# A change to a kernel

A Trainium2 kernel in Tile. Each change is traced through the code before it is run; then its result is given, and at the end why.

## The inputs

From the reference program:

~~~python
D_MODEL = 2048
BATCH = 1
SEQ = 512
DEPTH = 2
GRID_W = 64
CTX_LEN = 256
EPS = 1e-6
CHUNK = 128
A_WIDTH = D_MODEL // 2
A_GROUPS = 8
A_GROUP_DIM = A_WIDTH // A_GROUPS
B_HEADS = 8
B_QK_DIM = 64
B_V_DIM = 2 * B_QK_DIM
B_QK_WIDTH = B_HEADS * 2 * B_QK_DIM
B_WIDTH = B_HEADS * B_V_DIM
Q_BLOCK = 128
ROPE_BASE = 10000.0
C_WIDTH = D_MODEL
C_CONV_W = 31
C_PAD = (C_CONV_W - 1) // 2
A_U_END = A_WIDTH
A_V_END = A_U_END + A_WIDTH
A_G_END = A_V_END + A_WIDTH
B_Q_END = A_G_END + B_QK_WIDTH
B_K_END = B_Q_END + B_QK_WIDTH
B_V_END = B_K_END + B_WIDTH
EVEN_IN = B_V_END + B_WIDTH
EVEN_MIX = A_WIDTH + B_WIDTH
ODD_IN = 3 * C_WIDTH
N_EVEN = (DEPTH + 1) // 2
N_ODD = DEPTH // 2
kernel_name = "hybrid_gmlp_diffattn_conformer_prefix_dit"
_first_inputs = setup_inputs
~~~

The reference program's inputs, by name, type and shape:

~~~text
x: float32 [1, 512, 2048]
c: float32 [1, 2048]
ctx: float32 [1, 256, 2048]
c_ctx: float32 [2048]
e_norm_g: float32 [1, 2048]
e_ada_w: float32 [1, 2048, 6144]
e_ada_b: float32 [1, 6144]
e_w_in: float32 [1, 2048, 7168]
e_a_vnorm_g: float32 [1, 1024]
e_a_ws: float32 [1, 8, 128, 128]
e_a_bs: float32 [1, 8, 128]
e_b_qnorm_g: float32 [1, 64]
e_b_knorm_g: float32 [1, 64]
e_b_lambda: float32 [1, 4, 64]
e_b_onorm_g: float32 [1, 128]
e_w_out: float32 [1, 2048, 2048]
o_norm_g: float32 [1, 2048]
o_ada_w: float32 [1, 2048, 6144]
o_ada_b: float32 [1, 6144]
o_w_in: float32 [1, 2048, 6144]
o_dw_w: float32 [1, 31, 2048]
o_dw_b: float32 [1, 2048]
o_ln_g: float32 [1, 2048]
o_ln_b: float32 [1, 2048]
o_w_out: float32 [1, 2048, 2048]
~~~

## The kernel

This version passes the check below. Parts that the changes do not touch are left out, as marked.

~~~python
import math
from contextlib import ExitStack
import numpy as np
import concourse.bass as bass
import concourse.tile as tile
from concourse import mybir
from concourse.masks import make_identity
from concourse._compat import with_exitstack
F32 = mybir.dt.float32
F32R = mybir.dt.float32r
AF = mybir.ActivationFunctionType
ALU = mybir.AluOpType
AX = mybir.AxisListType
PSUM = bass.MemoryType.PSUM
DRAM = bass.MemoryType.DRAM
P = 128
D = 2048
KT = D // P
T = 512
NT = T // P
TC = 256
NTC = TC // P
TA = T + TC
GRID_W = 64
EPS = 1e-6
H = 8
DH = 64
AW = 1024
TAPS = 31
PAD = 15
C_U, C_AV, C_AG, C_Q, C_K, C_BV, C_BG = 0, 1024, 2048, 3072, 4096, 5120, 6144
W_AHEAD = 100
E_AHEAD = 600
F0 = 2
F1 = 3
FP = 24
LAMBDA_INIT = 0.8 - 0.6 * math.exp(-0.3 * 0)
@with_exitstack
def hybrid_layers_kernel(
    ctx: ExitStack,
    tc: tile.TileContext,
    x, c, cx, c_ctx, e_norm_g, e_ada_w, e_ada_b, e_w_in, e_a_vnorm_g, e_a_ws, e_a_bs,
    e_b_qnorm_g, e_b_knorm_g, e_b_lambda, e_b_onorm_g, e_w_out, o_norm_g, o_ada_w, o_ada_b,
    o_w_in, o_dw_w, o_dw_b, o_ln_g, o_ln_b, o_w_out, rope_cos, rope_sin, out,
):
    nc = tc.nc
    V, A, G, PE, SP = nc.vector, nc.scalar, nc.gpsimd, nc.tensor, nc.sync
    x, cx, out = x[0], cx[0], out[0]
    e_ada_w, e_w_in, e_w_out = e_ada_w[0], e_w_in[0], e_w_out[0]
    o_ada_w, o_w_in, o_w_out = o_ada_w[0], o_w_in[0], o_w_out[0]
    uid = [0]
    def nm(s):
        uid[0] += 1
        return f"{s}_{uid[0]}"
    def mm(o, l, r, start, stop):
        return PE.matmul(o, l, r, start=start, stop=stop)
    cp = ctx.enter_context(tc.tile_pool(name="cp", bufs=1))
    wp = ctx.enter_context(tc.tile_pool(name="wp", bufs=2))
    hp = ctx.enter_context(tc.tile_pool(name="hp", bufs=33))
    dr = ctx.enter_context(tc.tile_pool(name="dr", bufs=1, space=DRAM))
    def htile(s, dt=F32R):
        return hp.tile([P, T], dt, tag="h", name=nm(s))
    def dscr(shape, s):
        return dr.tile(shape, F32, name=s, tag=s)
    x1_s = dscr([KT, P, T], "x1_s")
    ug_s = dscr([8, P, T], "ug_s")
    q_s = dscr([H, 2, P, T], "q_s")
    k_s = dscr([H, 2, P, TA], "k_s")
    v_s = dscr([H, 2, TA, P], "v_s")
    y_s = dscr([2, KT, P, T], "y_s")
    def load_raw(W, r0, nk, c0, ncols):
        raw = wp.tile([P, nk, ncols], F32, tag="raw", bufs=3, name=nm("raw"))
        SP.dma_start(raw, W[r0 : r0 + nk * P, c0 : c0 + ncols].rearrange("(k p) n -> p k n", p=P))
        return raw
    def load_w(W, r0, nk, c0, ncols, lo_eng=None):
        with tc.high_priority(offset=W_AHEAD):
            raw = load_raw(W, r0, nk, c0, ncols)
            hi = wp.tile([P, nk, ncols], F32R, tag="whi", name=nm("whi"))
            lo = wp.tile([P, nk, ncols], F32R, tag="wlo", name=nm("wlo"))
            A.copy(hi, raw)
            (lo_eng or V).tensor_tensor(lo, raw, hi.bitcast(F32), op=ALU.subtract)
        return hi, lo
    def split(hi, lo, src, hi_eng=None):
        if hi_eng is V:
            V.tensor_copy(hi, src)
        else:
            A.copy(hi, src)
        V.tensor_tensor(lo, src, hi.bitcast(F32), op=ALU.subtract)
    def t_group(W, c0, mov, pool, tag, ntile=4, nk=4, lo_eng=None, hook=None, prologue=None):
        ncols = ntile * P
        ps = [pool.tile([P, T], F32, tag=tag, name=nm("tg")) for _ in range(ntile)]
        for gi in range(KT // nk):
            hi, lo = load_w(W, gi * nk * P, nk, c0, ncols, lo_eng)
            for j in range(ntile):
                for k in range(nk):
                    kt = gi * nk + k
                    mh, ml = mov[kt]
                    wh, wl = hi[:, k, j * P : (j + 1) * P], lo[:, k, j * P : (j + 1) * P]
                    mm(ps[j], wh, mh, kt == 0, False)
                    mm(ps[j], wl, mh, False, False)
# ... lines 101 to 103 left out
        return ps
    def t_half_steps(W, c0, mov, ps, lo_eng=None, hook=None, parts=((0, T),), after=None):
        ws = []
        for pi, (t0, t1) in enumerate(parts):
            for gi in range(2):
                if pi == 0:
                    ws.append(load_w(W, gi * 8 * P, 8, c0, 2 * P, lo_eng[gi] if isinstance(lo_eng, tuple) else lo_eng))
                hi, lo = ws[gi]
                for i in range(16):
                    j, k = i // 8, i % 8
                    kt = gi * 8 + k
                    mh, ml = mov[kt]
                    wh, wl = hi[:, k, j * P : (j + 1) * P], lo[:, k, j * P : (j + 1) * P]
                    o_ = ps[j][:, t0:t1]
                    mm(o_, wh, mh[:, t0:t1], kt == 0, False)
                    mm(o_, wl, mh[:, t0:t1], False, False)
                    mm(o_, wh, ml[:, t0:t1], False, kt == KT - 1)
                if hook and pi == 0:
                    hook(gi)
                yield
            if after:
                after(pi, t0, t1)
    def t_half(W, c0, mov, ps, *args):
        for _ in t_half_steps(W, c0, mov, ps, *args):
            pass
        return ps
    def m_granule(ps, stat, hi, lo, kts, k0):
        for b, (mov, t0) in enumerate(stat):
            for kt in kts:
                sh_, sl_ = mov[kt]
                k = kt - k0
                mm(ps[b], sh_[:, t0 : t0 + P], hi[:, k, :], kt == 0, False)
                mm(ps[b], sh_[:, t0 : t0 + P], lo[:, k, :], False, False)
                mm(ps[b], sl_[:, t0 : t0 + P], hi[:, k, :], False, kt == KT - 1)
    def m_block(W, c0, stat, pool, tag, hook=None):
        ps = [pool.tile([P, 512], F32, tag=tag, name=nm("mb")) for _ in stat]
        for gi in range(KT // 4):
            hi, lo = load_w(W, gi * 512, 4, c0, 512)
            m_granule(ps, stat, hi, lo, range(4 * gi, 4 * gi + 4), 4 * gi)
            if hook:
                hook(gi)
        return ps
    ident = cp.tile([P, P], F32, name="ident")
    make_identity(nc, ident)
    ones = cp.tile([P, P], F32, name="ones")
    V.memset(ones, 1.0)
    onesn = cp.tile([P, P], F32, name="onesn")
    V.memset(onesn, 1.0 / D)
    sel4 = cp.tile([P, 4], F32, name="sel4")
    V.tensor_copy(sel4, ident[:, 0:P:32])
    mhalf = cp.tile([P, 1], F32, name="mhalf")
    V.memset(mhalf, -0.5)
    def rstd_cols(dst, src, scale, tmp):
        n = dst.shape[1]
        V.tensor_scalar(tmp, src, scale, EPS, op0=ALU.mult, op1=ALU.add)
        G.tensor_tensor(dst, tmp, mhalf[:, 0:1].broadcast_to([P, n]), op=ALU.pow)
    def spread_cols(dst_ps, col, diag):
        n = col.shape[1]
        V.tensor_tensor(
            diag.rearrange("p (t q) -> p t q", q=P),
            ident.unsqueeze(1).broadcast_to([P, n, P]),
            col.unsqueeze(2).broadcast_to([P, n, P]),
            op=ALU.mult,
        )
        PE.matmul(dst_ps, ones, diag, start=True, stop=True)
    g1 = cp.tile([P, 96], F32, name="g1")
    g2 = cp.tile([P, 121], F32, name="g2")
    dwc = cp.tile([P, TAPS * KT], F32, name="dwc")
    cC, cCC, cEG, cEB = 0, 16, 32, 48
    cOG, cOB, cVG, cNG, cDB, cLG, cLB = 0, 16, 64, 72, 73, 89, 105
    e_b1 = cp.tile([P, KT], F32, name="e_b1")
    o_b1 = cp.tile([P, KT], F32, name="o_b1")
    gvh = cp.tile([P, 8], F32, name="gvh")
    gon = cp.tile([P, 1], F32, name="gon")
    gt1 = cp.tile([P, KT], F32, name="gt1")
    A2 = cp.tile([P, KT], F32, name="A2")
    sh2 = cp.tile([P, KT], F32, name="sh2")
    gt2 = cp.tile([P, KT], F32, name="gt2")
    sc_ = cp.tile([P, 2 * KT], F32, name="silu_c")
    lam = cp.tile([P, 1], F32, name="lam")
    nlam = cp.tile([P, 1], F32, name="nlam")
    ap_ = ctx.enter_context(tc.tile_pool(name="ap_", bufs=1))
    psM = ctx.enter_context(tc.tile_pool(name="psM", bufs=2, space=PSUM))
    p123 = ctx.enter_context(ExitStack())
    p12 = p123.enter_context(ExitStack())
    psA = p12.enter_context(tc.tile_pool(name="psA", bufs=6, space=PSUM))
    def zt(n=T):
        return psM.tile([P, n], F32, tag="m", name=nm("z"))
    p12a = p12.enter_context(ExitStack())
    rp = p12a.enter_context(tc.tile_pool(name="rp", bufs=1))
    hcp = p12a.enter_context(tc.tile_pool(name="hcp", bufs=18))
    tp = p12a.enter_context(tc.tile_pool(name="tp", bufs=2))
    def rows_view(v):
        n = 1
        for s in v.shape:
            n *= s
        names = [f"a{i}" for i in range(len(v.shape))]
        flat = v.rearrange(f"{' '.join(names)} -> ({' '.join(names)})") if len(names) > 1 else v
        return flat.rearrange("(r p) -> r p", p=P)
    rows1 = tp.tile([96, P], F32, tag="rows", name="rows1")
    for off, src in ((cC, c), (cCC, c_ctx), (cEG, e_norm_g), (cEB, e_ada_b)):
        rv = rows_view(src)
        SP.dma_start(rows1[off : off + rv.shape[0], :], rv)
    tpz = zt(96)
    PE.transpose(tpz, rows1, ident[:96, :96])
    V.tensor_copy(g1, tpz)
    S = rp.tile([P, KT, 32], F32, name="S")
    V.memset(S, 0.0)
    th = tp.tile([P, 2 * KT], F32, tag="small", name="th")
    A.activation(th, g1[:, cC : cC + 2 * KT], AF.Tanh, scale=0.5)
    V.scalar_tensor_tensor(sc_, th, 1.0, g1[:, cC : cC + 2 * KT], op0=ALU.add, op1=ALU.mult)
    V.tensor_scalar(sc_, sc_, 0.5, None, op0=ALU.mult)
    V.tensor_copy(S[:, :, 0:2], sc_.rearrange("p (v k) -> p k v", v=2))
    sel = rp.tile([P, 2], F32, name="sel")
    V.tensor_tensor(sel, ident[:, 0:2], ident[:, 32:34], op=ALU.add)
    V.tensor_tensor(sel, sel, ident[:, 64:66], op=ALU.add)
    V.tensor_tensor(sel, sel, ident[:, 96:98], op=ALU.add)
    V.tensor_scalar(e_b1, g1[:, cEB + KT : cEB + 2 * KT], 1.0, None, op0=ALU.add)
    xch = [[None] * 4 for _ in range(NT)]
    ssx = rp.tile([P, NT, 4], F32, name="ssx")
    ssc = rp.tile([P, NTC, 4], F32, name="ssc")
    for t in range(NT):
        for q in range(4):
# ... lines 227 to 229 left out
            junk = tp.tile([P, T], F32, tag="a", name=nm("junk"))
            A.activation(junk, xt, AF.Square, accum_out=ssx[:, t, q : q + 1])
    cch = [[None] * 4 for _ in range(NTC)]
    ada_ps = {}
    sets = [[2 * j, 2 * j + 1] for j in range(KT // 2)]
    def ada_load(j, q):
        k0, nk = sets[j][0], len(sets[j])
        nc_ = nk * P
        kq = 8 // nk
        if q >= KT // kq:
            return
        if q == KT // kq - 1:
            raw = ap_.tile([P, kq, 2 * nc_], F32, tag="acc", name=nm("raw"))
        else:
            raw = wp.tile([P, kq, 2 * nc_], F32, tag="raw", bufs=3, name=nm("raw"))
        for s, c0 in ((0, D), (1, 0)):
            last_ada[0] = SP.dma_start(
                raw[:, :, nc_ * s : nc_ * s + nc_],
                e_ada_w[q * kq * P : (q + 1) * kq * P, c0 + P * k0 : c0 + P * k0 + nc_].rearrange("(k p) n -> p k n", p=P),
            )
        if q == 0:
            ada_ps[j] = zt()
        for i in range(kq):
            g, kt = i % 4, q * kq + i
            PE.matmul(
                ada_ps[j][32 * g : 32 * g + 32, 0 : 2 * nc_], S[:, kt, :], raw[:, i, :],
                start=(kt < 4), stop=(kt >= KT - 4), skip_group_check=True,
            )
    last_ada = [None]
    rsx = rp.tile([P, NT], F32, name="rsx")
    rsc = rp.tile([P, NTC], F32, name="rsc")
    tmpx = rp.tile([P, NT], F32, name="tmpx")
    V.reduce_sum(tmpx, ssx, axis=AX.X)
    rstd_cols(rsx, tmpx, 1.0 / D, tmpx)
    diag = tp.tile([P, T], F32, tag="a", name="diagx")
    rbz = zt()
    spread_cols(rbz, rsx, diag)
    rb = rp.tile([P, T], F32, name="rb")
    V.tensor_copy(rb, rbz)
    def load_ctx():
        for t in range(NTC):
            for q in range(4):
                ct = hcp.tile([P, T], F32, tag="hc", name=nm("cx"))
                SP.dma_start(ct, cx[t * P : (t + 1) * P, q * 512 : (q + 1) * 512])
                cch[t][q] = ct
                junk = tp.tile([P, T], F32, tag="a", name=nm("junk"))
                A.activation(junk, ct, AF.Square, accum_out=ssc[:, t, q : q + 1])
        tmpc = rp.tile([P, NTC], F32, name="tmpc")
        V.reduce_sum(tmpc, ssc, axis=AX.X)
        rstd_cols(rsc, tmpc, 1.0 / D, tmpc)
        for q in range(4):
            for t in range(NTC):
                V.tensor_scalar(cch[t][q], cch[t][q], rsc[:, t : t + 1], None, op0=ALU.mult)
    xn = [None] * KT
    def make_xn(kt):
        z = psA.tile([P, T], F32, tag="m", name=nm("xz"))
        for t in range(NT):
            PE.transpose(z[:, t * P : (t + 1) * P], xch[t][kt // 4][:, (kt % 4) * P : (kt % 4 + 1) * P], ident)
        xn[kt] = htile("xn", F32)
        V.tensor_tensor(xn[kt], z, rb, op=ALU.mult)
    for kt in range(KT):
        make_xn(kt)
    hm = [None] * KT
    hcm = [None] * KT
    def make_h(kt, Acol, shcol):
        hf = tp.tile([P, T], F32, tag="c", name=nm("hf"))
        A.activation(hf, xn[kt], AF.Identity, bias=shcol[:, 0:1], scale=Acol[:, 0:1])
        hi, lo = htile("hhi"), htile("hlo")
        split(hi, lo, hf, V)
        hm[kt] = (hi, lo)
    def make_hc(kt, Acol, shcol):
        z = zt(TC)
        for t in range(NTC):
            PE.transpose(z[:, t * P : (t + 1) * P], cch[t][kt // 4][:, (kt % 4) * P : (kt % 4 + 1) * P], ident)
        hcf = tp.tile([P, TC], F32, tag="d", name=nm("hcf"))
        A.activation(hcf, z, AF.Identity, bias=shcol[:, 1:2], scale=Acol[:, 1:2])
        hc = hcp.tile([P, 2, TC], F32R, tag="hc", name=nm("hc"))
        split(hc[:, 0, :], hc[:, 1, :], hcf, V)
        hcm[kt] = (hc[:, 0, :], hc[:, 1, :])
    lat = lambda: [(hm, t * P) for t in range(NT)]
    both = lambda: [(hm, t * P) for t in range(NT)] + [(hcm, t * P) for t in range(NTC)]
    k0ps = [psA.tile([P, 512], F32, tag="m", name=nm("mb")) for _ in range(NT + NTC)]
    with tc.manual_schedule(engines={mybir.EngineType.PE, mybir.EngineType.SP}):
        wks = {0: load_w(e_w_in, 0, 4, C_K, 512)}
        for q in range(4):
            ada_load(0, q)
        work = []
        NS = len(sets)
        for j in range(NS):
            nk = len(sets[j])
            pc = tp.tile([P, T], F32, tag="b", name=nm("pc"))
            A.copy(pc[:, 0 : 2 * nk * P], ada_ps[j][:, 0 : 2 * nk * P])
            zc = zt(8)
            for i in range(2 * nk):
                PE.matmul(zc[:, 2 * i : 2 * i + 2], pc[:, i * P : (i + 1) * P], sel, start=True, stop=True)
            cols = []
            for i, kt in enumerate(sets[j]):
                Ac = tp.tile([P, 2], F32, tag="Ac", bufs=6, name=nm("Ac"))
                sh = tp.tile([P, 2], F32, tag="shc", bufs=6, name=nm("shc"))
                V.tensor_scalar(Ac, zc[:, 2 * i : 2 * i + 2], e_b1[:, kt : kt + 1], g1[:, cEG + kt : cEG + kt + 1], op0=ALU.add, op1=ALU.mult)
                V.tensor_scalar(sh, zc[:, 2 * (nk + i) : 2 * (nk + i) + 2], g1[:, cEB + kt : cEB + kt + 1], None, op0=ALU.add)
                cols.append((Ac, sh))
            for kt, (Ac, sh) in zip(sets[j], cols):
                make_h(kt, Ac, sh)
            hcs = [lambda kt=kt, c=c: make_hc(kt, *c) for kt, c in zip(sets[j], cols)]
            mg = lambda b, st, kt: m_granule([k0ps[b]], [st], *wks[kt // 4], (kt,), 4 * (kt // 4))
            lats = [lambda b=b, kt=kt: mg(b, lat()[b], kt) for kt in sets[j] for b in range(NT)]
            ctxs = [lambda b=b, kt=kt: mg(NT + b, (hcm, b * P), kt) for kt in sets[j] for b in range(NTC)]
            if j == 0:
                work += lats
                now = hcs + ctxs
            elif j == NS - 1:
                now = lats + hcs + ctxs
            else:
                now = hcs[:1] + lats[:2] + hcs[1:] + lats[2:] + ctxs
            for q in range(4):
                if j + 1 < NS:
                    ada_load(j + 1, q)
                    if j == 0 and q == 3:
                        load_ctx()
                    if q == 2 and sets[j][-1] % 4 == 3 and sets[j][-1] < KT - 1:
                        wks[sets[j][-1] // 4 + 1] = load_w(e_w_in, (sets[j][-1] + 1) * P, 4, C_K, 512)
                n = (0, 3, 3, 2)[q] if j == 0 else 3 + q % 2
                if j and q == 3:
                    work += now
                for f in work[:n]:
                    f()
                del work[:n]
# ... lines 358 to 361 left out
    with tc.issue_after(last_ada[0].ins):
        cos_t = tp.tile([P, NT, DH], F32, tag="a", name="cos_t")
        sin_t = tp.tile([P, NT, DH], F32, tag="b", name="sin_t")
# ... lines 365 to 367 left out
        for i, gsrc in enumerate((e_b_qnorm_g, e_b_knorm_g)):
            gb = rp.tile([P, DH], F32, name=f"gb{i}")
# ... lines 370 to 372 left out
            gr = rp.tile([P, DH], F32, name=f"gr{i}")
# ... lines 374 to 377 left out
            CG = rp.tile([P, NT, DH], F32, name=f"CG{i}")
            SG = rp.tile([P, NT, DH], F32, name=f"SG{i}")
            V.tensor_tensor(CG, cos_t, gb.unsqueeze(1).broadcast_to([P, NT, DH]), op=ALU.mult)
            V.tensor_tensor(SG, sin_t, gr.unsqueeze(1).broadcast_to([P, NT, DH]), op=ALU.mult)
            gains.append(gb)
            CGs.append(CG)
            SGs.append(SG)
    ada_jobs = []
    for W, c0, kind in ((e_ada_w, 2 * D, 0), (o_ada_w, D, 1), (o_ada_w, 0, 2), (o_ada_w, 2 * D, 3)):
        for jt in range(KT):
            ada_jobs.append((W, c0, kind, jt))
    ada_state = {"i": 0, "acc": None}
    def ada_step(zalloc, n=1):
        for _ in range(n):
            if ada_state["i"] >= len(ada_jobs):
                return
            W, c0, kind, jt = ada_jobs[ada_state["i"]]
            ada_state["i"] += 1
            raw = load_raw(W, jt * P, 1, c0, D)[:, 0, :]
            if jt == 0:
                ada_state["acc"] = ap_.tile([P, D], F32, tag="acc", name=nm("acc"))
# ... lines 399 to 401 left out
            if jt == KT - 1:
                acc = ada_state["acc"]
                z = zalloc(T)
                for g in range(4):
                    PE.matmul(
                        z[32 * g : 32 * g + 32, :], ones[:, 0:32], acc[:, g * T : (g + 1) * T],
                        start=True, stop=True, skip_group_check=True,
                    )
                A.copy(acc[:, 0:T], z)
                z = zalloc(KT)
                for i in range(4):
                    PE.matmul(z[:, 4 * i : 4 * i + 4], acc[:, i * P : (i + 1) * P], sel4, start=True, stop=True)
                z = z.rearrange("p (i g) -> p g i", g=4)
                v4 = lambda a: a.rearrange("p (g i) -> p g i", i=4)
# ... lines 416 to 420 left out
                elif kind == 2:
                    V.tensor_tensor(v4(sh2), z, v4(g2[:, cOB : cOB + KT]), op=ALU.add)
                else:
                    V.tensor_tensor(v4(gt2), z, v4(g2[:, cOB + 2 * KT : cOB + 3 * KT]), op=ALU.add)
                    V.tensor_scalar(gt2, gt2, 0.25, None, op0=ALU.mult)
    def qk_post(ps, which, tt, half, tok0, dst, rope):
        sq = tp.tile([P, 512], F32, tag="a", name=nm("sq"))
        A.activation(sq, ps, AF.Square)
        ms = tp.tile([P, 8], F32, tag="ms", bufs=4, name=nm("ms"))
        rs = tp.tile([P, 8], F32, tag="rs", bufs=4, name=nm("rs"))
        V.reduce_sum(ms, sq.rearrange("p (g d) -> p g d", d=DH), axis=AX.X)
        rstd_cols(rs, ms, 1.0 / DH, ms)
        tn = tp.tile([P, 512], F32, tag="b", name=nm("tn"))
        g3 = lambda a: a.rearrange("p (g d) -> p g d", d=DH)
        V.tensor_tensor(g3(tn), g3(ps), rs.unsqueeze(2).broadcast_to([P, 8, DH]), op=ALU.mult)
        r = tp.tile([P, 512], F32, tag="c", name=nm("rot"))
        if rope:
            CG, SG = CGs[which], SGs[which]
            g5 = lambda a: a.rearrange("p (g a b d) -> p (g a) b d", g=8, a=2, b=2)
            s5 = SG[:, tt, :].rearrange("p (a b d) -> p a b d", a=2, b=2)
            t5 = lambda a, b: a.rearrange("p (g a b d) -> p g a b d", g=8, a=2, b=2)[:, :, :, b, :]
            for b in range(2):
                V.tensor_tensor(
                    t5(r, b), t5(tn, 1 - b),
                    s5[:, :, b, :].unsqueeze(1).broadcast_to([P, 8, 2, 16]),
                    op=ALU.mult,
                )
            V.tensor_tensor(g3(tn), g3(tn), CG[:, tt, :].unsqueeze(1).broadcast_to([P, 8, DH]), op=ALU.mult)
            V.tensor_tensor(r, r, tn, op=ALU.add)
        else:
            V.tensor_tensor(g3(r), g3(tn), gains[which].unsqueeze(1).broadcast_to([P, 8, DH]), op=ALU.mult)
        z = zt()
        for i in range(4):
            PE.transpose(z[:, i * P : (i + 1) * P], r[:, i * P : (i + 1) * P], ident)
        hi = tp.tile([P, 4, P], F32R, tag="hi", name=nm("qkhi"))
        lo = tp.tile([P, 4, P], F32R, tag="lo", name=nm("qklo"))
        split(hi, lo, z.rearrange("p (a b) -> p a b", b=P))
        for s, tl in ((0, hi), (1, lo)):
            SP.dma_start(
                dst[4 * half : 4 * half + 4, s, :, tok0 : tok0 + P].rearrange("h p t -> p h t"), tl.bitcast(F32)
            )
    def v_post(ps, half, tok0):
        hi = tp.tile([P, 4, P], F32R, tag="hi", name=nm("vhi"))
        lo = tp.tile([P, 4, P], F32R, tag="lo", name=nm("vlo"))
        split(hi, lo, ps.rearrange("p (a b) -> p a b", b=P))
        for s, tl in ((0, hi), (1, lo)):
            SP.dma_start(
                v_s[4 * half : 4 * half + 4, s, tok0 : tok0 + P, :].rearrange("h t d -> t h d"), tl.bitcast(F32)
            )
    def k_done(ps, half):
        for b in range(NT + NTC):
            qk_post(ps[b], 1, b, half, b * P, k_s, b < NT)
    def v_done(ps, half):
        for b in range(NT + NTC):
            v_post(ps[b], half, b * P)
    def q_done(ps, half):
        for b in range(NT):
            qk_post(ps[b], 0, b, half, b * P, q_s, True)
    hook = lambda gi: ada_step(zt, 1)
    hook2 = lambda gi: ada_step(zt, 2)
    k_done(k0ps, 0)
    ps = m_block(e_w_in, C_BV, both(), psA, "m", hook)
    v_done(ps, 0)
    with tc.issue_after(last_ada[0].ins):
        rows2 = tp.tile([121, P], F32, tag="rows", name="rows2")
        for off, src in ((cOG, o_norm_g), (cOB, o_ada_b), (cVG, e_a_vnorm_g), (cNG, e_b_onorm_g), (cDB, o_dw_b), (cLG, o_ln_g), (cLB, o_ln_b)):
            rv = rows_view(src)
            SP.dma_start(rows2[off : off + rv.shape[0], :], rv)
        tpz2 = zt(121)
        PE.transpose(tpz2, rows2, ident[:121, :121])
        V.tensor_copy(g2, tpz2)
        dwz = zt(TAPS * KT)
        dwv = o_dw_w.rearrange("l t (k p) -> (l t k) p", p=P)
        for i in range(4):
            r = tp.tile([124, P], F32, tag="rows", name=nm("dwr"))
            SP.dma_start(r, dwv[i * 124 : (i + 1) * 124, :])
            PE.transpose(dwz[:, i * 124 : (i + 1) * 124], r, ident[:124, :124])
        V.tensor_scalar(dwc, dwz, 0.5, None, op0=ALU.mult)
        V.tensor_scalar(o_b1, g2[:, cOB + KT : cOB + 2 * KT], 1.0, None, op0=ALU.add)
        V.tensor_scalar(gvh, g2[:, cVG : cVG + 8], 0.5, None, op0=ALU.mult)
        V.tensor_scalar(gon, g2[:, cNG : cNG + 1], 0.5 * (1.0 - LAMBDA_INIT), None, op0=ALU.mult)
        lv = tp.tile([P, 4, DH], F32, tag="a", name="lv")
        SP.dma_start(lv, e_b_lambda[0].partition_broadcast(P))
        lp = tp.tile([P, 2, DH], F32, tag="b", name="lp")
        ls = tp.tile([P, 2], F32, tag="small", name="ls")
        lv4 = lv.rearrange("p (a b) d -> p a b d", b=2)
        V.tensor_tensor(lp, lv4[:, :, 0, :], lv4[:, :, 1, :], op=ALU.mult)
        V.reduce_sum(ls, lp, axis=AX.X)
        le = tp.tile([P, 2], F32, tag="small", name="le")
        A.activation(le, ls, AF.Exp)
        V.tensor_tensor(lam, le[:, 0:1], le[:, 1:2], op=ALU.subtract)
        V.tensor_scalar(lam, lam, LAMBDA_INIT, None, op0=ALU.add)
# ... lines 513 to 522 left out
    bp = p12b.enter_context(tc.tile_pool(name="bp", bufs=2))
    c2 = p12b.enter_context(tc.tile_pool(name="c2", bufs=1))
    bsb = c2.tile([P, 8, P], F32, name="bsb")
    SP.dma_start(bsb, e_a_bs[0].partition_broadcast(P))
    V.tensor_scalar(bsb, bsb, 0.5, None, op0=ALU.mult)
    wsh = c2.tile([P, 8, P], F32R, name="wsh")
    wsl = c2.tile([P, 8, P], F32R, name="wsl")
    wsr = bp.tile([P, 8, P], F32, tag="wv", bufs=9, name="wsr")
    SP.dma_start(wsr, e_a_ws[0].rearrange("g q p -> q g p"))
    def spatial_weights(hb):
        z = zt()
        for i in range(4):
            PE.transpose(z[:, i * P : (i + 1) * P], wsr[:, 4 * hb + i, :], ident)
        sl = slice(4 * hb, 4 * hb + 4)
        split(wsh[:, sl, :], wsl[:, sl, :], z.rearrange("p (a b) -> p a b", b=P))
    avt = [bp.tile([P, AW], F32, tag="wv", bufs=9, name=nm("avt")) for _ in range(NT)]
    ssv = c2.tile([P, NT, 2], F32, name="ssv")
    rsv = c2.tile([P, NT], F32, name="rsv")
    for hb in range(2):
        ps = m_block(e_w_in, C_AV + 512 * hb, lat(), psA, "m", hook2)
        for t in range(NT):
            av_ = avt[t][:, 512 * hb : 512 * hb + 512]
            A.activation(av_, ps[t], AF.Gelu)
            junk = bp.tile([P, 512], F32, tag="mx", name=nm("junk"))
            A.activation(junk, av_, AF.Square, accum_out=ssv[:, t, hb : hb + 1])
        spatial_weights(hb)
    vn = []
    for t in range(NT):
        hi = bp.tile([P, AW], F32R, tag="wv", bufs=9, name=nm("vnh"))
# ... lines 552 to 554 left out
        lo = bp.tile([P, AW], F32R, tag="wv", bufs=9, name=nm("vnl"))
        A.activation(hi, avt[t], AF.Copy, scale=rsv[:, t : t + 1])
        V.scalar_tensor_tensor(lo, avt[t], rsv[:, t : t + 1], hi.bitcast(F32), op0=ALU.mult, op1=ALU.subtract)
        vn.append((hi, lo))
    for ug in range(2):
        ps = t_group(e_w_in, C_U + 512 * ug, hm, psA, "m", hook=hook2)
        for j in range(4):
            g = 4 * ug + j
            gu = bp.tile([P, T], F32, tag="gu", bufs=3, name=nm("gu"))
            A.activation(gu, ps[j], AF.Gelu)
            z = zt()
            for n in range(NT):
                o_ = z[:, n * P : (n + 1) * P]
                vh, vl = vn[n][0][:, g * P : (g + 1) * P], vn[n][1][:, g * P : (g + 1) * P]
                mm(o_, vh, wsh[:, g, :], True, False)
                mm(o_, vh, wsl[:, g, :], False, False)
                mm(o_, vl, wsh[:, g, :], False, True)
            mx = bp.tile([P, T], F32, tag="mx", name=nm("mx"))
            V.scalar_tensor_tensor(
                mx.rearrange("p (n q) -> p n q", q=P), z.rearrange("p (n q) -> p n q", q=P), gvh[:, g : g + 1],
                bsb[:, g, :].unsqueeze(1).broadcast_to([P, NT, P]), op0=ALU.mult, op1=ALU.add,
            )
            V.tensor_tensor(mx, mx, gu, op=ALU.mult)
            SP.dma_start(ug_s[g], mx)
    p12.close()
    p3 = p123.enter_context(ExitStack())
    psS = p3.enter_context(tc.tile_pool(name="psS", bufs=1, space=PSUM))
    psT = p3.enter_context(tc.tile_pool(name="psT", bufs=2, space=PSUM))
    psO = p3.enter_context(tc.tile_pool(name="psO", bufs=1, space=PSUM))
    at = p3.enter_context(tc.tile_pool(name="at", bufs=2))
    def zt3(n=T):
        return psT.tile([P, n], F32, tag="t", name=nm("t3"))
    sbg = {}
    ym = [None] * KT
    def y_out(kt, a, b):
# ... lines 590 to 593 left out
        else:
            yh = at.tile([P, T], F32R, tag="yh", bufs=1, name=nm("yh"))
            yl = at.tile([P, T], F32R, tag="yl", bufs=1, name=nm("yl"))
        if b is None:
            b = at.tile([P, T], F32, tag="ugl", bufs=1, name=nm("ugl"))
            SP.dma_start(b, ug_s[kt])
        V.tensor_tensor(a, a, b, op=ALU.mult)
# ... lines 601 to 604 left out
    def y_load(kt):
        yh, yl = htile("yh"), htile("yl")
        SP.dma_start(yh.bitcast(F32), y_s[0][kt])
        SP.dma_start(yl.bitcast(F32), y_s[1][kt])
        ym[kt] = (yh, yl)
    ps0 = [None, None]
    def fill_stream():
        jobs = []
        for i in range(4):
            jobs += [("bg", i, e_w_in, C_BG + 256 * i), ("ag", i, e_w_in, C_AG + 256 * i)]
        jobs.append(("y", 0, e_w_out, 0))
        grans = [(n, gi) for n in range(9) for gi in range(2)]
        def load(n, gi):
            return load_w(jobs[n][2], gi * 8 * P, 8, jobs[n][3], 2 * P, G)
        nxt = load(0, 0)
        for x, (n, gi) in enumerate(grans):
            kind, i = jobs[n][:2]
            w, nxt = nxt, (load(*grans[x + 1]) if x + 1 < len(grans) else None)
            if gi == 0:
                ps = ps0 if kind == "y" else [None, None]
# ... lines 625 to 633 left out
            for j, k in seq:
                kt = 8 * gi + k
                if ps[j] is None:
                    ps[j] = psM.tile([P, T], F32, tag="m", name=nm("fm"))
# ... lines 638 to 644 left out
                if kt == KT - 1 and kind != "y":
                    th = at.tile([P, T], F32, tag="th", bufs=1, name=nm("th"))
                    A.activation(th, ps[j], AF.Tanh, scale=0.5)
                    if kind == "bg":
                        sg = at.tile([P, T], F32, tag="sbg", bufs=2, name=nm("sbg"))
# ... lines 650 to 657 left out
    def fill(n):
        while n > 0 and not held:
            r = next(fs, None)
            if r != "more":
                held.append(r)
            n -= 1
    KQ, VV, S0, OT, PP = {}, {}, {}, {}, {}
    def load_kq(h):
        kk = at.tile([P, 2, TA], F32R, tag="kk", bufs=2, name=nm("kk"))
        qq = at.tile([P, 4, T], F32R, tag="qq", bufs=2, name=nm("qq"))
        for s in range(2):
            ds_ = slice(DH * s, DH * s + DH)
            SP.dma_start(kk[ds_].bitcast(F32), k_s[h, s].rearrange("(m d) t -> d m t", d=DH))
        for s in range(2):
            ds_ = slice(DH * s, DH * s + DH)
            SP.dma_start(qq[ds_].bitcast(F32), q_s[h].rearrange("s (m d) t -> d (s m) t", d=DH))
        KQ[h] = ([kk[:, m, :] for m in range(2)], [[qq[:, 2 * s + m, :] for s in range(2)] for m in range(2)])
    def load_v(h):
        vv = at.tile([P, 12, P], F32R, tag="vv", bufs=1, name=nm("vv"))
        SP.dma_start(vv.bitcast(F32), v_s[h].rearrange("s (k p) d -> p (s k) d", p=P))
        VV[h] = (vv[:, 0:6], vv[:, 6:12])
    EX = {}
    def scores(h, qt):
        KK, QQ = KQ[h]
        if qt == 0:
            S0[h] = at.tile([P, NT], F32, tag="s0", name=nm("s0"))
        Sx = psS.tile([P, 2, TA], F32, tag="s", name=nm("S"))
# ... lines 685 to 688 left out
        mx = at.tile([P, 2], F32, tag="mx", name=nm("mx"))
# ... lines 690 to 692 left out
    def weights(h, qt):
        Sx, mx = EX[h, qt]
        s0 = S0[h]
        s1 = at.tile([P, 1], F32, tag="s1", name=nm("s1"))
        e = [None, None]
        for m in (1, 0):
            e[m] = at.tile([P, TA], F32, tag=f"e{m}", bufs=2 if m == 0 else 1, name=nm("e"))
            A.activation(e[m], Sx[:, m, :], AF.Exp, bias=mx[:, m : m + 1],
                         accum_out=s0[:, qt : qt + 1] if m == 0 else s1)
        w1 = at.tile([P, 1], F32, tag="w1", name=nm("w1"))
# ... lines 703 to 706 left out
    def turn(h, qt):
        e = EX.pop((h, qt))
        if qt % 2 == 0:
            PP[h, qt // 2] = tuple(at.tile([P, 6, 2 * P], F32R, tag=t, bufs=1, name=nm(t)) for t in ("ph", "pl"))
        ph, pl = PP[h, qt // 2]
        us = slice((qt % 2) * P, (qt % 2 + 1) * P)
        for k0, nk in ((0, 4), (4, 2)):
            z = zt3(nk * P)
            for k in range(nk):
                PE.transpose(z[:, k * P : (k + 1) * P], e[:, (k0 + k) * P : (k0 + k + 1) * P], ident)
            split(ph[:, k0 : k0 + nk, us], pl[:, k0 : k0 + nk, us], z.rearrange("p (k q) -> p k q", q=P))
    def values(h, pair):
        if pair == 0:
            OT[h] = psO.tile([P, T], F32, tag="o", name=nm("oT"))
        oT = OT[h]
        ph, pl = PP.pop((h, pair))
        vh, vl = VV[h]
        ps_ = slice(pair * 2 * P, (pair + 1) * 2 * P)
        for k in range(6):
            mm(oT[:, ps_], vh[:, k, :], ph[:, k, :], k == 0, False)
            mm(oT[:, ps_], vh[:, k, :], pl[:, k, :], False, False)
            mm(oT[:, ps_], vl[:, k, :], ph[:, k, :], False, k == 5)
    def head_sums(h):
        oT = OT.pop(h)
        sq = at.tile([P, T], F32, tag="sq", bufs=1, name=nm("sq"))
        A.activation(sq, oT, AF.Square)
        yb = at.tile([P, T], F32, tag="yb", bufs=1, name=nm("yb"))
        V.scalar_tensor_tensor(yb, oT, gon[:, 0:1], sbg.pop(h), op0=ALU.mult, op1=ALU.mult)
        def head_norm():
# ... lines 736 to 739 left out
            r0 = at.tile([P, NT], F32, tag="r0", name=nm("r0"))
            rr = at.tile([P, NT], F32, tag="rr", name=nm("rr"))
# ... lines 742 to 746 left out
            def head_out():
                diag = at.tile([P, T], F32, tag="sq", bufs=1, name=nm("dg"))
                z = zt3()
                spread_cols(z, rr, diag)
                y_out(8 + h, yb, z)
# ... lines 752 to 793 left out
    psA = ctx.enter_context(tc.tile_pool(name="psA4", bufs=6, space=PSUM))
    rs4 = ctx.enter_context(tc.tile_pool(name="rs4", bufs=16))
    sg4 = ctx.enter_context(tc.tile_pool(name="sg4", bufs=12))
    t4 = ctx.enter_context(tc.tile_pool(name="t4", bufs=2))
    def z4(n=T):
        return psM.tile([P, n], F32, tag="m", name=nm("z4"))
    def mt():
        return psA.tile([P, T], F32, tag="m", name=nm("m4"))
    def tt(s, tag, bufs=1, n=T):
        return t4.tile([P, n], F32, tag=tag, bufs=bufs, name=nm(s))
    def token_rstd(acc, t0, t1, scale):
        n = (t1 - t0) // P
        z = z4(n)
        for t in range(n):
            PE.matmul(z[:, t : t + 1], acc[:, t0 + t * P : t0 + (t + 1) * P], ones[:, 0:1], start=True, stop=True)
        r = tt("r", "r", 2, n)
        rstd_cols(r, z, scale, r)
        dg = tt("dg", "b", 1, t1 - t0)
        z = z4(t1 - t0)
        spread_cols(z, r, dg)
        return z
    x1, xTs = [], []
    qacc = tt("qacc", "qacc")
    def x_tiles(og):
        xg = []
        for t in range(NT):
            xt = sg4.tile([P, 2 * P], F32, tag="sg", name=nm("xg"))
            SP.dma_start(xt, x[t * P : (t + 1) * P, 256 * og : 256 * og + 256])
            xg.append(xt)
        for j in range(2):
# ... lines 824 to 826 left out
            xr = sg4.tile([P, T], F32, tag="sg", name=nm("xr"))
            A.copy(xr, z)
            xTs.append(xr)
            x1.append(rs4.tile([P, T], F32, tag="res", name=nm("x1")))
    def x1_done(i, ps, t0, t1):
        ts_ = slice(t0, t1)
        V.scalar_tensor_tensor(x1[i][:, ts_], ps[:, ts_], gt1[:, i : i + 1], xTs[i][:, ts_], op0=ALU.mult, op1=ALU.add)
        SP.dma_start(x1_s[i][:, ts_], x1[i][:, ts_])
        if i == 0:
            A.activation(qacc[:, ts_], x1[i][:, ts_], AF.Square)
        else:
            sq = tt("sq", "sq")
            A.activation(sq[:, ts_], x1[i][:, ts_], AF.Square)
            V.tensor_tensor(qacc[:, ts_], qacc[:, ts_], sq[:, ts_], op=ALU.add)
        A.activation(x1[i][:, ts_], x1[i][:, ts_], AF.Copy, scale=A2[:, i : i + 1])
# ... lines 842 to 859 left out
    HALVES = ((0, 256), (256, 512))
    ada4 = lambda gi: ada_step(z4, 1)
    def first_x1(gi):
        if gi == 0:
            x_tiles(0)
            for j in range(2):
                x1_done(j, ps0[j], 0, T)
        ada4(gi)
# ... lines 868 to 876 left out
    def last_x1(pi, t0, t1):
        with tc.high_priority(offset=300):
            for j in range(2):
                x1_done(14 + j, ps[j], t0, t1)
        if pi == 0:
            make_h2(t0, t1)
# ... lines 883 to 885 left out
    zs = [None] * KT
    macc = tt("macc", "qacc")
    def ab_group(gi):
# ... lines 889 to 893 left out
        for j in range(4):
            a_ = sg4.tile([P, T], F32, tag="sg", name=nm("a"))
            A.copy(a_, ps[j])
            aa.append(a_)
        ps = t_group(o_w_in, D + 512 * gi, h2, psA, "m", lo_eng=G)
        ys = []
        for j in range(4):
            y2 = sg4.tile([P, T + 2 * PAD], F32, tag="sg", name=nm("y2"))
# ... lines 902 to 908 left out
    def conv(i, y2):
        z = z4()
        w = lambda t: dwc[:, t * KT + i : t * KT + i + 1]
        V.tensor_scalar(z, y2[:, 0:T], w(0), g2[:, cDB + i : cDB + i + 1], op0=ALU.mult, op1=ALU.add)
        zi = rs4.tile([P, T], F32, tag="res", name=nm("z"))
        for t in range(1, TAPS):
            V.scalar_tensor_tensor(zi if t == TAPS - 1 else z, y2[:, t : t + T], w(t), z, op0=ALU.mult, op1=ALU.add)
        if i == 0:
            G.tensor_copy(macc, zi)
        else:
            G.tensor_tensor(macc, macc, zi, op=ALU.add)
        zs[i] = zi
    sgs = [None] * KT
    def g_group(gi, hook=None):
        ps = t_group(o_w_in, 2 * D + 512 * gi, h2, psA, "m", lo_eng=G, hook=hook)
        with tc.high_priority(offset=E_AHEAD):
            for j in range(4):
                sg = sg4.tile([P, T], F32, tag="sg", name=nm("sg"))
                A.activation(sg, ps[j], AF.Tanh, scale=0.5)
                V.scalar_tensor_tensor(sg, sg, 1.0, ps[j], op0=ALU.add, op1=ALU.mult)
                sgs[4 * gi + j] = sg
    ys = ab_group(0)
    for gi in range(4):
        nxt = ab_group(gi + 1) if gi < 3 else g_group(0)
        for j in range(4):
            conv(4 * gi + j, ys[j])
        ys = nxt
    vacc = tt("vacc", "qacc")
    def ln_chain():
        mb = z4()
        PE.matmul(mb, onesn, macc, start=True, stop=True)
        for i in range(KT):
            V.tensor_tensor(zs[i], zs[i], mb, op=ALU.subtract)
            if i == 0:
                A.activation(vacc, zs[i], AF.Square)
            else:
                sq = tt("sq", "a", 2)
                A.activation(sq, zs[i], AF.Square)
                V.tensor_tensor(vacc, vacc, sq, op=ALU.add)
            if i % 4 == 3:
                yield
        rb3 = token_rstd(vacc, 0, T, 1.0 / D)
        for i in range(KT):
            V.tensor_tensor(zs[i], zs[i], rb3, op=ALU.mult)
            A.activation(zs[i], zs[i], AF.Identity, bias=g2[:, cLB + i : cLB + i + 1], scale=g2[:, cLG + i : cLG + i + 1])
            th = tt("th", "a", 2)
            A.activation(th, zs[i], AF.Tanh, scale=0.5)
            V.scalar_tensor_tensor(zs[i], th, 1.0, zs[i], op0=ALU.add, op1=ALU.mult)
            if i % 4 == 3:
                yield
    chain = ln_chain()
    for gi in range(1, 4):
# ... lines 961 to 964 left out
    for i in range(KT):
        V.tensor_tensor(zs[i], zs[i], sgs[i], op=ALU.mult)
        hi, lo = htile("y2h"), htile("y2l")
        split(hi, lo, zs[i])
        y2m.append((hi, lo))
    for og in range(4):
        ps = t_group(o_w_out, 512 * og, y2m, psA, "m", lo_eng=G)
        for j in range(4):
            i = 4 * og + j
            xr = tt("xr", "a", 2)
            SP.dma_start(xr, x1_s[i])
            V.scalar_tensor_tensor(xr, ps[j], gt2[:, i : i + 1], xr, op0=ALU.mult, op1=ALU.add)
            z = z4()
            for t in range(NT):
                PE.transpose(z[:, t * P : (t + 1) * P], xr[:, t * P : (t + 1) * P], ident)
            ot = sg4.tile([P, T], F32, tag="sg", name=nm("ot"))
            A.copy(ot, z)
# ... lines 982 to 984 left out
def rope_tables():
    ax = DH // 2
    inv = (np.float32(10000.0) ** (-np.arange(0, ax, 2, dtype=np.float32) / np.float32(ax))).astype(np.float32)
    pos = np.arange(T)
    row = (pos // GRID_W).astype(np.float32)
    col = (pos % GRID_W).astype(np.float32)
    ar, ac = row[:, None] * inv[None, :], col[:, None] * inv[None, :]
    ang = np.concatenate([ar, ar, ac, ac], axis=-1)
    sign = np.where((np.arange(DH) // 16) % 2 == 0, -1.0, 1.0).astype(np.float32)
    return np.cos(ang).astype(np.float32), (np.sin(ang) * sign[None, :]).astype(np.float32)
_INS = ['x', 'c', 'ctx', 'c_ctx', 'e_norm_g', 'e_ada_w', 'e_ada_b', 'e_w_in', 'e_a_vnorm_g', 'e_a_ws', 'e_a_bs',
        'e_b_qnorm_g', 'e_b_knorm_g', 'e_b_lambda', 'e_b_onorm_g', 'e_w_out', 'o_norm_g', 'o_ada_w', 'o_ada_b',
        'o_w_in', 'o_dw_w', 'o_dw_b', 'o_ln_g', 'o_ln_b', 'o_w_out']
_OUTS = [((1, 512, 2048), 'float32')]
def kernel(**inputs):
# ... lines 1000 to 1006 left out
    for name, a in vals:
        arrays[f"in_{name}_dram"] = a
        args.append(nc.dram_tensor(f"in_{name}_dram", a.shape, mybir.dt.from_np(a.dtype), kind="ExternalInput").ap())
    for i, (shape, dtype) in enumerate(_OUTS):
        dt = mybir.dt.from_np(np.dtype(dtype))
        args.append(nc.dram_tensor(f"out_{i}_dram", shape, dt, kind="ExternalOutput").ap())
# ... lines 1013 to 1018 left out
~~~

## The check

Each version is built for the chip and then run in the instruction-level simulator with its race detector on. The run must end, and the outputs must be finite and agree with the reference within bounds. A version can fail by a data race, a semaphore race, a deadlock, NaN or inf, wrong values, a read of memory that it has not written, or a refusal by the build. The simulator fills memory that was never written with NaN and refuses most reads of bytes that still belong to an earlier tile. Tile gives a tile its slot at its first write; tiles of one tag take their slots in the order in which the code first writes them, while other ready work may be reordered; a deadlock over slots is found when the kernel is built.

## Change 1, to the kernel above

~~~diff
--- before.py
+++ after.py
@@ -69,7 +69,7 @@
     v_s = dscr([H, 2, TA, P], "v_s")
     y_s = dscr([2, KT, P, T], "y_s")
     def load_raw(W, r0, nk, c0, ncols):
-        raw = wp.tile([P, nk, ncols], F32, tag="raw", bufs=3, name=nm("raw"))
+        raw = wp.tile([P, nk, ncols], F32, tag="raw", bufs=4, name=nm("raw"))
         SP.dma_start(raw, W[r0 : r0 + nk * P, c0 : c0 + ncols].rearrange("(k p) n -> p k n", p=P))
         return raw
     def load_w(W, r0, nk, c0, ncols, lo_eng=None):
@@ -214,10 +214,6 @@
     V.scalar_tensor_tensor(sc_, th, 1.0, g1[:, cC : cC + 2 * KT], op0=ALU.add, op1=ALU.mult)
     V.tensor_scalar(sc_, sc_, 0.5, None, op0=ALU.mult)
     V.tensor_copy(S[:, :, 0:2], sc_.rearrange("p (v k) -> p k v", v=2))
-    sel = rp.tile([P, 2], F32, name="sel")
-    V.tensor_tensor(sel, ident[:, 0:2], ident[:, 32:34], op=ALU.add)
-    V.tensor_tensor(sel, sel, ident[:, 64:66], op=ALU.add)
-    V.tensor_tensor(sel, sel, ident[:, 96:98], op=ALU.add)
     V.tensor_scalar(e_b1, g1[:, cEB + KT : cEB + 2 * KT], 1.0, None, op0=ALU.add)
     xch = [[None] * 4 for _ in range(NT)]
     ssx = rp.tile([P, NT, 4], F32, name="ssx")
@@ -241,7 +237,7 @@
         if q == KT // kq - 1:
             raw = ap_.tile([P, kq, 2 * nc_], F32, tag="acc", name=nm("raw"))
         else:
-            raw = wp.tile([P, kq, 2 * nc_], F32, tag="raw", bufs=3, name=nm("raw"))
+            raw = wp.tile([P, kq, 2 * nc_], F32, tag="raw", bufs=4, name=nm("raw"))
         for s, c0 in ((0, D), (1, 0)):
             last_ada[0] = SP.dma_start(
                 raw[:, :, nc_ * s : nc_ * s + nc_],
@@ -264,7 +260,7 @@
     diag = tp.tile([P, T], F32, tag="a", name="diagx")
     rbz = zt()
     spread_cols(rbz, rsx, diag)
-    rb = rp.tile([P, T], F32, name="rb")
+    rb = tp.tile([P, T], F32, tag="hl", bufs=3, name="rb")
     V.tensor_copy(rb, rbz)
     def load_ctx():
         for t in range(NTC):
@@ -301,7 +297,7 @@
         z = zt(TC)
         for t in range(NTC):
             PE.transpose(z[:, t * P : (t + 1) * P], cch[t][kt // 4][:, (kt % 4) * P : (kt % 4 + 1) * P], ident)
-        hcf = tp.tile([P, TC], F32, tag="d", name=nm("hcf"))
+        hcf = tp.tile([P, TC], F32, tag="c", name=nm("hcf"))
         A.activation(hcf, z, AF.Identity, bias=shcol[:, 1:2], scale=Acol[:, 1:2])
         hc = hcp.tile([P, 2, TC], F32R, tag="hc", name=nm("hc"))
         split(hc[:, 0, :], hc[:, 1, :], hcf, V)
@@ -319,9 +315,12 @@
             nk = len(sets[j])
             pc = tp.tile([P, T], F32, tag="b", name=nm("pc"))
             A.copy(pc[:, 0 : 2 * nk * P], ada_ps[j][:, 0 : 2 * nk * P])
-            zc = zt(8)
+            zq = zt(2 * nk * P)
             for i in range(2 * nk):
-                PE.matmul(zc[:, 2 * i : 2 * i + 2], pc[:, i * P : (i + 1) * P], sel, start=True, stop=True)
+                PE.transpose(zq[:, i * P : (i + 1) * P], pc[:, i * P : (i + 1) * P], ident)
+            zc = tp.tile([P, 2 * nk, 2], F32, tag="zc", name=nm("zc"))
+            V.reduce_sum(zc, zq.rearrange("p (i g r) -> p i r g", g=4, r=32)[:, :, 0:2, :], axis=AX.X)
+            zc = zc.rearrange("p i v -> p (i v)")
             cols = []
             for i, kt in enumerate(sets[j]):
                 Ac = tp.tile([P, 2], F32, tag="Ac", bufs=6, name=nm("Ac"))
@@ -452,16 +451,16 @@
         z = zt()
         for i in range(4):
             PE.transpose(z[:, i * P : (i + 1) * P], r[:, i * P : (i + 1) * P], ident)
-        hi = tp.tile([P, 4, P], F32R, tag="hi", name=nm("qkhi"))
-        lo = tp.tile([P, 4, P], F32R, tag="lo", name=nm("qklo"))
+        hi = tp.tile([P, 4, P], F32R, tag="hl", bufs=3, name=nm("qkhi"))
+        lo = tp.tile([P, 4, P], F32R, tag="hl", bufs=3, name=nm("qklo"))
         split(hi, lo, z.rearrange("p (a b) -> p a b", b=P))
         for s, tl in ((0, hi), (1, lo)):
             SP.dma_start(
                 dst[4 * half : 4 * half + 4, s, :, tok0 : tok0 + P].rearrange("h p t -> p h t"), tl.bitcast(F32)
             )
     def v_post(ps, half, tok0):
-        hi = tp.tile([P, 4, P], F32R, tag="hi", name=nm("vhi"))
-        lo = tp.tile([P, 4, P], F32R, tag="lo", name=nm("vlo"))
+        hi = tp.tile([P, 4, P], F32R, tag="hl", bufs=3, name=nm("vhi"))
+        lo = tp.tile([P, 4, P], F32R, tag="hl", bufs=3, name=nm("vlo"))
         split(hi, lo, ps.rearrange("p (a b) -> p a b", b=P))
         for s, tl in ((0, hi), (1, lo)):
             SP.dma_start(
@@ -569,12 +568,12 @@
                 mm(o_, vh, wsh[:, g, :], True, False)
                 mm(o_, vh, wsl[:, g, :], False, False)
                 mm(o_, vl, wsh[:, g, :], False, True)
+            z3 = z.rearrange("p (n q) -> p n q", q=P)
+            V.scalar_tensor_tensor(
+                z3, z3, gvh[:, g : g + 1], bsb[:, g, :].unsqueeze(1).broadcast_to([P, NT, P]), op0=ALU.mult, op1=ALU.add,
+            )
             mx = bp.tile([P, T], F32, tag="mx", name=nm("mx"))
-            V.scalar_tensor_tensor(
-                mx.rearrange("p (n q) -> p n q", q=P), z.rearrange("p (n q) -> p n q", q=P), gvh[:, g : g + 1],
-                bsb[:, g, :].unsqueeze(1).broadcast_to([P, NT, P]), op0=ALU.mult, op1=ALU.add,
-            )
-            V.tensor_tensor(mx, mx, gu, op=ALU.mult)
+            V.tensor_tensor(mx, z, gu, op=ALU.mult)
             SP.dma_start(ug_s[g], mx)
     p12.close()
     p3 = p123.enter_context(ExitStack())
@@ -937,21 +936,23 @@
     def ln_chain():
         mb = z4()
         PE.matmul(mb, onesn, macc, start=True, stop=True)
+        vp = z4()
         for i in range(KT):
             V.tensor_tensor(zs[i], zs[i], mb, op=ALU.subtract)
             if i == 0:
-                A.activation(vacc, zs[i], AF.Square)
+                A.activation(vp, zs[i], AF.Square)
             else:
                 sq = tt("sq", "a", 2)
                 A.activation(sq, zs[i], AF.Square)
-                V.tensor_tensor(vacc, vacc, sq, op=ALU.add)
+                V.tensor_tensor(vacc if i == KT - 1 else vp, vp, sq, op=ALU.add)
             if i % 4 == 3:
                 yield
+        yield
         rb3 = token_rstd(vacc, 0, T, 1.0 / D)
         for i in range(KT):
             V.tensor_tensor(zs[i], zs[i], rb3, op=ALU.mult)
             A.activation(zs[i], zs[i], AF.Identity, bias=g2[:, cLB + i : cLB + i + 1], scale=g2[:, cLG + i : cLG + i + 1])
-            th = tt("th", "a", 2)
+            th = z4()
             A.activation(th, zs[i], AF.Tanh, scale=0.5)
             V.scalar_tensor_tensor(zs[i], th, 1.0, zs[i], op0=ALU.add, op1=ALU.mult)
             if i % 4 == 3:
~~~

### Trace

1. The diff, hunk by hunk.
 - `load_raw` and `ada_load`: tag "raw" of `wp` goes from 3 to 4 slots, each [P, 4, 512] F32 or equal.
 - `sel` in `rp` and its three adds are removed.
 - `rb` moves from `rp` to tag "hl" of `tp`, 3 slots.
 - `hcf` moves from tag "d" to tag "c"; "d" disappears.
 - `zc` from matmuls with `sel` becomes four transposes into `zq` (psM) and a `reduce_sum` into a small tile, tag "zc".
 - `qk_post` and `v_post`: "hi" and "lo" (2 slots each) become "hl" with 3 slots.
 - Spatial gate: the scale and add run in place on PSUM `z`, and the product goes to `mx`.
 - `ln_chain`: the running sum sits in `vp` (psM), the last add goes to `vacc`, one `yield` is added, and `th` moves to psM.

2. "raw" slots. `raw = wp.tile([P, nk, ncols], F32, tag="raw", bufs=4, ...)`. With nk=4, ncols=512 a slot is 4·512·4 = 8192 bytes; with nk=8, ncols=256 it is 8192; with nk=1, ncols=D it is 8192. In `ada_load` nk=2, kq=4 and 2·nc_=512 again give 8192. The tag therefore grows from 24576 to 32768 bytes. `wp` is entered on `ctx`, so that growth lasts through every phase. Does each phase have room? Steps 3 to 7 add it up.

3. Permanent pools, in bytes, small tiles rounded to 32.
 - `cp`: ident, ones, onesn 1536; sel4 and mhalf 64; g1 384; g2 512; dwc 31·16·4 = 1984; e_b1 and o_b1 128; gvh and gon 64; gt1, A2, sh2, gt2 256; silu_c 128; lam and nlam 64. Sum 5120.
 - `wp`: raw 32768, whi 2·8192, wlo 2·8192. Sum 65536.
 - `hp`: 33·2048 = 67584.
 - `ap_`: 8192.
 The total is 146432; before the change it was 138240. The Trainium skill's SBUF page gives 224 KiB active minus a 16 KiB descriptor scratch on trn2, about 208 KiB usable, or 212992 bytes.

4. Phase p12a after the change.
 - `rp`: S 2048, ssx 64, ssc, rsx, rsc, tmpx, tmpc 160, gb and gr 1024, CG and SG 4096. Sum 7392.
 - `hcp`: 18·2048 = 36864.
 - `tp`: rows 1024, small 256, a, b and c 12288, hl 6144, Ac and shc 384, ms and rs 256, zc 64. Sum 20416.
 Phase 64672, total 211104 against 212992. On the printed tiles this phase fits with 1888 bytes over, because "d", "hi"/"lo", `rb` and `sel` gave back about 6 KiB.

5. Phase p12b. `bp`: wv 9·4096, mx 2·2048, gu 3·2048 = 47104. `c2`: bsb, wsh and wsl 12288 plus small tiles. About 59.5 KB, total near 206 KB; it fits.

6. Phase p3. `p12.close()` frees p12, then `at` is opened while `wp`, `hp`, `ap_` and `cp` stay open. Tags of `at`, in bytes:
 - kk 2·(2·768·4) = 12288; qq 2·(4·512·4) = 16384; vv 12·128·4 = 6144.
 - e0 2·3072 and e1 3072 = 9216.
 - ph and pl 2·(6·256·4) = 12288.
 - yh and yl 4096; ugl 2048; th 2048; sbg 2·2048 = 4096; sq 2048; yb 2048.
 Sum 72704, and the small tags s0, mx, s1, w1, r0, rr add 6·64 = 384. Phase 73088.
 Before the change: 138240 + 73088 = 211328, under 212992 by 1664. After it: 146432 + 73088 = 219520, over by 6528. Left-out lines of `y_out`, `weights` and `head_norm` can only add tags to this sum. No hunk shrinks a tag of `at`.

7. Phase 4. `rs4` 16·2048 = 32768. `sg4` 12 slots of the largest tile, 542·4 = 2168 rounded to 2176: 26112. `t4`, on the printed tiles: qacc 2048, r 64, b 2048, sq 2048, a 4096 = 10304. On the printed tiles phase 69184, total 215616, over by 2624. Moving `th` to PSUM frees nothing, since "a" still serves `sq` and `xr`, and "qacc" still serves `vacc`. Before the change this was 207424 on the printed tiles, and it fitted. So two phases cross the limit by the same 8192 bytes.

8. `zq`. Does the sum still add the four quadrant rows? `ada_ps[j][32 * g : 32 * g + 32, ...]` is written for g = 0..3, with rows 2..31 zero through `V.memset(S, 0.0)`, so all 128 rows of `pc` are finite. A transpose puts row 32g+r of block i at column 128i+32g+r. The view `(i g r) -> p i r g` cut to r 0:2 and reduced over g gives [P, 4, 2], and after the flattening column 2i+v is the pair that `zc[:, 2 * i : 2 * i + 2]` reads. The values match the old product with `sel`, and VectorE may read PSUM.

9. "hl" with 3 slots. `rb` is written first; its last reader is `make_xn(15)`, before any `qk_post`. Then hi and lo of each call rotate over three slots, each released when its own DMA has read it. The release needs nothing from a later tile, so no cycle forms. `hcf` in "c" is [P, 256] inside a 512-column slot, and is read only by `split` before later reuse.

10. Gate. `z3` is read and written by one VectorE instruction with the same access pattern, which is one PSUM tensor input and an fp32 output; `bsb` is in SBUF. The product then reads `z` from PSUM and `gu` from SBUF. Legal, with the value unchanged.

11. `ln_chain`. psM has 2 slots: `mb` and `vp` fill them. `vacc` receives the full sum at i = 15, so `vp` is free before `token_rstd` asks for more. Later `rb3` holds one slot and `th` takes the other; `th` is released by its reader, so each next `th` can proceed. The chain now yields nine times rather than eight; the lines that drive it (961 to 964) are left out, so whether it is drained stays open.

12. Weighing. The slot algebra, the sums and the PSUM operands close. The extra `yield` is only an open possibility. The space totals of steps 6 and 7 are fixed at build time on every schedule: the fourth "raw" slot was paid for in p12a alone, while `at` and the phase 4 pools, which had at most about 5.4 KiB to spare, were not reduced. The forecast is that the build refuses the kernel for lack of SBUF space when `at` is placed.

Verdict before the run: the build refuses it (chance of passing: 13 in 100).

### Result

The version was refused by the build.

~~~text
ValueError: Not enough space for pool "at" with 71.375 kb per partition, max_allocated=0 in MemoryType.SB. There was 64.84375 kb per partition left
  Pool allocated at kernel.py:583
  line 1015, in kernel: hybrid_layers_kernel(tc, *args)
~~~

## Trying a fix

Step 6 found it: the message's 71.375 kb is its 73088 bytes for "at"; 64.84375 kb left is 66400, so 6688 are missing. Step 7's phase needs the same cure: the fourth "raw" slot must end with `p12`, whose pools alone paid for it.

~~~diff
--- before.py
+++ after.py
@@ -70,5 +70,5 @@
     y_s = dscr([2, KT, P, T], "y_s")
     def load_raw(W, r0, nk, c0, ncols):
-        raw = wp.tile([P, nk, ncols], F32, tag="raw", bufs=4, name=nm("raw"))
+        raw = rawp.tile([P, nk, ncols], F32, tag="raw", name=nm("raw"))
         SP.dma_start(raw, W[r0 : r0 + nk * P, c0 : c0 + ncols].rearrange("(k p) n -> p k n", p=P))
         return raw
@@ -188,4 +188,5 @@
     p12 = p123.enter_context(ExitStack())
     psA = p12.enter_context(tc.tile_pool(name="psA", bufs=6, space=PSUM))
+    rawp = p12.enter_context(tc.tile_pool(name="raw12", bufs=4))
     def zt(n=T):
         return psM.tile([P, n], F32, tag="m", name=nm("z"))
@@ -238,5 +239,5 @@
             raw = ap_.tile([P, kq, 2 * nc_], F32, tag="acc", name=nm("raw"))
         else:
-            raw = wp.tile([P, kq, 2 * nc_], F32, tag="raw", bufs=4, name=nm("raw"))
+            raw = rawp.tile([P, kq, 2 * nc_], F32, tag="raw", name=nm("raw"))
         for s, c0 in ((0, D), (1, 0)):
             last_ada[0] = SP.dma_start(
@@ -577,4 +578,5 @@
             SP.dma_start(ug_s[g], mx)
     p12.close()
+    rawp = ctx.enter_context(tc.tile_pool(name="raw34", bufs=3))
     p3 = p123.enter_context(ExitStack())
     psS = p3.enter_context(tc.tile_pool(name="psS", bufs=1, space=PSUM))
~~~

With three slots from `p12.close()` on, 74592 bytes remain for "at", 1504 more than it asks, and phase 4 returns to its old total. `p12` keeps four. The new pool reuses bytes of `raw12`, so its first loads wait only for finished phase work, which needs nothing later. The risks are unseen lines that close `p123` or drive `ln_chain`, and the change's untested PSUM rotation. Chance of passing: 80 in 100.

The patched version passed the check.

The run confirms that the build now places "at" and all later pools, and that the kernel passes; it was not run on a chip. The patch cures the fault: "raw" has four slots through `p12` and three afterwards. It gives up the fourth slot in p3 and phase 4, which have no room for it, and the reuse of `raw12`'s bytes can add waits where `p12` ends. The forecast's doubts about left-out lines and PSUM rotation did not come true.

## Why change 1 failed

The rule comes from the message: a pool must fit in what the open pools leave. `wp` is entered on `ctx`, so its "raw" tag occupies SBUF in every phase, while the savings of the change lie in `tp` and `rp`, which are closed before `at` opens. Before the change the third slot was the last one, and "at" fitted with 1504 bytes to spare.

On a chip. The build refuses this version, so no program exists and nothing reaches a chip.

The trace in hindsight. Step 6 decided it: the left-out lines added no space to its sum for `at`.

Its margins are off. "over by 6528" is 73088 − 66400 = 6688, and "under 212992 by 1664" is 1504. The message leaves 160 bytes less than the 212992 limit and the 146432 of step 3 give; nothing printed shows where they went.

If those 160 bytes are also taken in the phases of steps 4 and 7, which no message shows, "1888 bytes over" is 1728, and "over by 2624" becomes 2784 on the printed tiles.

Step 7's phase 4 shortage was never reported by a run, and its size rests partly on left-out lines. The patched version lacks it, since `raw34` has three slots. Step 9's reason is false in one point: `split` reads `hi` in the subtraction that writes `lo`, so `hi` is held until `lo`, a later tile of the same tag, has a slot. Its conclusion stands, because three slots hold both and the tiles of earlier calls are released without them; the patched version keeps this tag.

The refusal left step 11's open doubt about the extra `yield` unsettled. The patched version keeps that hunk and passes.

To carry over. When a change enlarges a pool, add up the SBUF of every phase in which that pool is open, not only of the one that gave up the space.
